# A change to a kernel

A Trainium2 kernel in Tile for eight cores. Each change is traced through the code before it is run; then its result is given, and at the end why.

## The inputs

From the reference program:

~~~python
D_MODEL = 1024
BATCH = 1
SEQ = 256
DEPTH = 2
GRID_W = 64
CTX_LEN = 256
D_FF = 2816
MIX_W = D_MODEL
A_W = MIX_W // 2
B_W = MIX_W - A_W
GMLP_GROUPS = 4
GMLP_CH = A_W // GMLP_GROUPS
GMLP_CHUNK = 128
HGRN_HEADS = 4
HGRN_K = B_W // HGRN_HEADS
HGRN_V = B_W // HGRN_HEADS
HGRN_CHUNK = 64
IN_W = 2 * A_W + 5 * B_W
N_MOD = 9
EPS = 1e-6
POS_THETA = 10000.0
kernel_name = "hybrid_gmlp_hgrn2_diffusion_trunk"
_first_inputs = setup_float32
_narrow_inputs = setup_float32
~~~

The reference program's inputs, by name, type and shape, before any split over the cores:

~~~text
x: bfloat16 [1, 256, 1024]
c: bfloat16 [1, 1024]
ctx: bfloat16 [1, 256, 1024]
c_ctx: bfloat16 [1024]
w_ada: bfloat16 [2, 1024, 9216]
b_ada: bfloat16 [2, 9216]
norm_ffn1_g: bfloat16 [2, 1024]
norm_mix_g: bfloat16 [2, 1024]
norm_ffn2_g: bfloat16 [2, 1024]
ffn1_w1: bfloat16 [2, 1024, 2816]
ffn1_w3: bfloat16 [2, 1024, 2816]
ffn1_w2: bfloat16 [2, 2816, 1024]
ffn2_w1: bfloat16 [2, 1024, 2816]
ffn2_w3: bfloat16 [2, 1024, 2816]
ffn2_w2: bfloat16 [2, 2816, 1024]
w_in: bfloat16 [2, 1024, 3584]
w_out: bfloat16 [2, 1024, 1024]
gmlp_ws: bfloat16 [2, 4, 128, 128]
gmlp_bs: bfloat16 [2, 4, 128]
gmlp_norm_g: bfloat16 [2, 512]
hgrn_lb_fwd: bfloat16 [2, 512]
hgrn_lb_bwd: bfloat16 [2, 512]
hgrn_norm_g: bfloat16 [2, 512]
norm_final_g: bfloat16 [1024]
~~~

## The kernel

This version passes the check below. Parts that the changes do not touch are left out, as marked.

~~~python
import numpy as np
import ml_dtypes
import concourse.bass as bass
from concourse import mybir
BF = mybir.dt.bfloat16
F16 = mybir.dt.float16
F32 = mybir.dt.float32
ACT = mybir.ActivationFunctionType
ALU = mybir.AluOpType
GROUPS = [list(range(8))]
ALL = ("core_a", "core_b", "hbm")
QUAD = ("core_a", "core_b")
D = 1024
FF = 352
LEVELS = [64, 32, 16, 8, 4, 2, 1]
CLAMP = -40.0
# ... lines 17 to 22 stand in the diff
        "x": s3,
        "ctx": s3,
        "norm_ffn1_g": (None, ALL),
        "norm_mix_g": (None, ALL),
        "norm_ffn2_g": (None, ALL),
        "ffn1_w1": s3,
        "ffn1_w3": s3,
        "ffn1_w2": (None, ALL, None),
        "ffn2_w1": s3,
        "ffn2_w3": s3,
        "ffn2_w2": (None, ALL, None),
        "w_out": s3,
        "gmlp_ws": (None, QUAD, None, None),
        "gmlp_bs": (None, QUAD, None),
        "gmlp_norm_g": (None, QUAD),
        "hgrn_lb_fwd": (None, QUAD),
        "hgrn_lb_bwd": (None, QUAD),
        "hgrn_norm_g": (None, QUAD),
    }
def _tables():
    n = 128
    idx = np.arange(n)
    cf = np.zeros((n, 8, n), np.float16)
    cb = np.zeros((n, 8, n), np.float16)
    mask = np.zeros((n, 2, 512), np.float32)
    for l, m in enumerate(LEVELS):
# ... lines 49 to 64 left out
        cf[:t + 1, 7, t] = 1
        cb[t:, 7, t] = 1
    for j in range(64):
        mask[j, 0, 448 + j] = 1
        mask[64 + j, 1, 448 + j] = 1
    cef = (idx[:, None] > idx[None, :]).astype(np.float16)
    ceb = (idx[:, None] < idx[None, :]).astype(np.float16)
    t16 = np.concatenate([cf.reshape(n, -1), cb.reshape(n, -1), cef, ceb], axis=1)
    tbf = mask.reshape(n, -1).astype(ml_dtypes.bfloat16)
    ident = np.eye(n, dtype=ml_dtypes.bfloat16)
    rows = np.repeat(np.arange(4), 64).astype(np.float32)
    cols = np.tile(np.arange(64), 4).astype(np.float32)
    q = D // 4
    freq = (10000.0 ** (-np.arange(q, dtype=np.float32) / q)).astype(np.float32)
    ar = rows[:, None] * freq[None]
    ac = cols[:, None] * freq[None]
    pos = np.concatenate([np.sin(ar), np.cos(ar), np.sin(ac), np.cos(ac)], axis=-1)
    pos = np.ascontiguousarray(pos.T.astype(np.float32))
    flags = np.zeros((8, 128, 2), np.float32)
    for r in range(8):
        flags[r, :, 0] = r % 2
        flags[r, :, 1] = 1 - r % 2
    return t16, tbf, ident, pos, flags
# ... lines 88 to 98 stand in the diff
        a(tmp, tmp, ACT.Ln, bias=self.one[:np_])
        a(out, tmp, ACT.Exp, scale=-1.0)
    def rsqrt(self, out, in_, n, np_=128):
        a = self.nc.scalar.activation
        a(out, in_, ACT.Ln, scale=1.0 / n, bias=self.eps[:np_])
        a(out, out, ACT.Exp, scale=-0.5)
    def exchange(self, name, parts):
        with self.tc.collective(replica_groups=GROUPS, shared_outs=[p[0] for p in parts],
                                sems=len(parts), stream=name) as cc:
            incs = []
            for sem, (dst, src, kind, pat) in zip(cc.sems, parts):
                incs.append(cc.remote_dma_broadcast_einops(dst, src, remote_sem=sem, **{kind: pat}))
            for sem, inc, p in zip(cc.sems, incs, parts):
                cc.wait_inc(sem, inc, acquire=[p[0]])
    def setup(self):
        nc, ins = self.nc, self.ins
        t16, tbf, ident, pos, flags = _tables()
        d_t16 = nc.inline_tensor(t16, name="tab16")
        d_tbf = nc.inline_tensor(tbf, name="tabbf")
        d_id = nc.inline_tensor(ident, name="tabid")
        d_pos = nc.inline_tensor(pos, name="tabpos")
        d_fl = nc.inline_tensor(flags, name="tabflags")
        nc.scalar.preload_act_table_set("natural_log_exp_and_others")
# ... lines 122 to 129 left out
        self.ones_bf = self.t([128, 128], BF, "ones_bf")
        nc.vector.memset(self.ones_bf[:], 1.0)
        self.ones_f16 = self.t([128, 1], F16, "ones_f16")
        nc.vector.memset(self.ones_f16[:], 1.0)
        self.ones8 = self.t([8, 128], F32, "ones8")
        nc.vector.memset(self.ones8[:], 1.0)
        rowsA = self.t([32, 128], BF, "rowsA")
        nc.scalar.dma_start(rowsA[0:8, :], ins["c"].rearrange("o (k p) -> (o k) p", p=128))
        nc.scalar.dma_start(rowsA[8:16, :], ins["c_ctx"].rearrange("(k p) -> k p", p=128))
        self.ident = self.t([128, 128], BF, "ident")
        nc.scalar.dma_start(self.ident[:], d_id[:, :])
        nc.scalar.dma_start(rowsA[16:18, :], ins["norm_ffn1_g"][:, :])
        nc.scalar.dma_start(rowsA[18:20, :], self.bias_rows(0, "A"))
        self.wq = []
        self.wA, self.wB, self.wC, self.w13, self.w2, self.win, self.wo = {}, {}, {}, {}, {}, {}, {}
        self.load_ada(0, "A")
        xrow = {}
        for s, nm in ((LAT, "x"), (CTX, "ctx")):
            xr = self.t([128, 2, 128], BF, f"xrow{s}")
            nc.scalar.dma_start(xr[:], ins[nm].rearrange("o (a p) f -> p (o a) f", p=128))
            xrow[s] = xr
# ... lines 151 to 153 left out
        rowsB = self.t([32, 128], BF, "rowsB")
        self.bcol = {(0, "A"): (0, 18)}
        r = 0
        for l, part, n in ((0, "B", 3), (0, "C", 4), (1, "A", 2), (1, "B", 3), (1, "C", 4)):
            nc.sync.dma_start(rowsB[r:r + n, :], self.bias_rows(l, part))
# ... lines 159 to 161 left out
        for nm in ("mix", "ffn2", "gmlp", "hgrn"):
            src = ins[f"norm_{nm}_g" if nm in ("mix", "ffn2") else f"{nm}_norm_g"]
            nc.sync.dma_start(rowsB[r:r + 2, :], src[:, :])
            self.gpos[nm] = r
            r += 2
        nb = r
        self.load_ada(0, "B")
# ... lines 169 to 171 left out
        self.phi, self.nphi = fl[:, 0:1], fl[:, 1:2]
        lbraw = self.t([128, 2, 2, 128], BF, "lbraw")
        for d, nm in enumerate(("hgrn_lb_fwd", "hgrn_lb_bwd")):
            nc.gpsimd.dma_start(lbraw[:, d], ins[nm][:, :].partition_broadcast(128))
        self.bs = self.t([128, 2, 128], BF, "bs")
        nc.gpsimd.dma_start(self.bs[:], ins["gmlp_bs"].rearrange("l o t -> (l o) t").partition_broadcast(128))
        self.gf = self.t([128, 1024], BF, "gf")
        self.load_win(0)
        self.tab16 = self.t([128, 2304], F16, "tab16")
        self.wdma(self.tab16[:], d_t16[:, :])
        self.tabbf = self.t([128, 1024], BF, "tabbf")
        self.wdma(self.tabbf[:], d_tbf[:, :])
        wsr = self.t([128, 2, 128], BF, "wsr")
        nc.sync.dma_start(wsr[:], ins["gmlp_ws"].rearrange("l o t s -> t (l o) s"))
        self.load_ada(0, "C")
        self.load_wo(0)
        self.load_w13(0, 2)
        self.load_w2(0, 2)
        self.load_ada(1, "A")
        self.load_w13(1, 1)
        self.load_ada(1, "B")
        self.load_w2(1, 1)
        self.load_win(1)
        self.load_ada(1, "C")
        self.load_wo(1)
        self.load_w13(1, 2)
        self.load_w2(1, 2)
        self.wdma(self.gf[:], ins["norm_final_g"][:].partition_broadcast(128))
        zc = self.t([16, 128], F32, "c_z")
        nc.vector.tensor_scalar(zc[:], rowsA[0:16, :], CLAMP, None, op0=ALU.max)
        tm = self.t([16, 128], F32, "c_t")
        sg = self.t([16, 128], F32, "c_s")
        self.sigma(sg[:], zc[:], tm[:], 16)
# ... lines 205 to 215 stand in the diff
        self.bcols = {0: colsA}
        self.do_ada(0, "A")
        self.x = {}
# ... lines 219 to 225 stand in the diff
            else:
# ... lines 227 to 233 stand in the diff
        z = self.t([128, 2, 128], F32, "lb_z", None, "zf")
        nc.vector.tensor_tensor(z[:], lbraw[:, :, 1, :], lbraw[:, :, 0, :], op=ALU.subtract)
        nc.vector.tensor_scalar(z[:], z[:], CLAMP, None, op0=ALU.max)
        tm2 = self.t([128, 2, 128], F32, "lb_t", None, "lt")
        self.lb = self.t([128, 2, 128], F32, "lb")
        self.sigma(self.lb[:], z[:], tm2[:])
        self.omlb = self.t([128, 2, 128], F32, "omlb")
        nc.vector.tensor_scalar(self.omlb[:], self.lb[:], -1.0, 1.0, op0=ALU.mult, op1=ALU.add)
# ... lines 242 to 248 stand in the diff
        if len(self.wq) >= 2:
            self.tc.add_manual_dep(
                ins, self.wq[-2].name,
                mybir.DependencyInfo(mybir.DependencyClass.Sync, mybir.DependencyReason.DATA),
                reason="weight loads in turn")
        self.wq.append(ins)
    def bias_rows(self, l, part):
        b, pid = self.ins["b_ada"], self.pid
        if part == "A":
            return b[l].rearrange("(j f) -> j f", f=1024)[0:2, bass.ds(pid * 128, 128)]
        n, base = {"B": (384, 2048), "C": (512, 5120)}[part]
        return b[l, bass.ds(pid * n + base, n)].rearrange("(j p) -> j p", p=128)
    def gcol(self, which, l):
        if which == "ffn1":
            return self.bcols[0][:, 16 + l:17 + l]
        c = self.gpos[which] + l
        return self.bcols[1][:, c:c + 1]
    def load_ada(self, l, part):
        src, pid = self.ins["w_ada"][l], self.pid
        if part == "A":
            w = self.t([128, 8, 256], BF, "wA")
            for j in (1, 0):
# ... lines 271 to 274 left out
        n, base = {"B": (384, 2048), "C": (512, 5120)}[part]
# ... lines 276 to 279 left out
        (self.wB if part == "B" else self.wC)[l] = w
    def load_w13(self, l, f):
        w = self.t([128, 8, 2 * FF], BF, f"w13_{f}")
        for k in range(0, 8, 4):
            for h, nm in enumerate((f"ffn{f}_w1", f"ffn{f}_w3")):
                self.wdma(w[:, k:k + 4, h * FF:(h + 1) * FF],
                          self.ins[nm][l, k * 128:(k + 4) * 128, :].rearrange("(k p) c -> p k c", p=128))
        self.w13[l, f] = w
    def load_w2(self, l, f):
        w2 = self.t([128, 3, 1024], BF, f"w2_{f}")
        src = self.ins[f"ffn{f}_w2"]
        self.wdma(w2[:, 0:2, :], src[l, 0:256, :].rearrange("(k p) c -> p k c", p=128))
        self.wdma(w2[:96, 2, :], src[l, 256:352, :])
        self.w2[l, f] = w2
    def load_win(self, l):
        w = self.t([128, 8, 896], BF, "win")
        for j, blk in enumerate((3, 4, 5, 1, 0, 2, 6)):
            self.wdma(
                w[:, :, j * 128:(j + 1) * 128],
                self.ins["w_in"][l, :, bass.ds(self.head * 128 + blk * 512, 128)].rearrange(
                    "(k p) c -> p k c", p=128))
        self.win[l] = w
    def load_wo(self, l):
        w = self.t([128, 8, 128], BF, "wo")
        self.wdma(w[:], self.ins["w_out"][l].rearrange("(k p) c -> p k c", p=128))
        self.wo[l] = w
    def do_ada(self, l, part):
        nc = self.nc
        w, n = {"A": (self.wA, 2), "B": (self.wB, 3), "C": (self.wC, 4)}[part]
        w = w[l]
        bi, off = self.bcol[l, part]
# ... lines 311 to 317 stand in the diff
                                self.bcols[bi][:, off:off + n].unsqueeze(2).broadcast_to([128, n, 2]), op=ALU.add)
        if part == "A":
            self.mods[l, part] = (None, m)
            return
        g = self.t([128, 8 * n, 2], F32, f"mods{part}{l}")
        self.exchange("mods", [(g[:].rearrange("p (r j) s -> p r (j s)", r=8), m[:].rearrange("p j s -> p (j s)"),
                                "repeat", "R p f -> S p R f")])
        own = self.t([128, n, 2], F32, f"own{part}{l}")
        nc.vector.tensor_copy(
            own[:], g[:].rearrange("p (m k) s -> p m k s", k=8)[:, :, bass.ds(self.pid, 1), :].rearrange(
                "p m o s -> p (m o) s"))
        self.mods[l, part] = (g, own)
    def mod_part(self, l, j):
        part, base = ("A", 0) if j < 2 else (("B", 2) if j < 5 else ("C", 5))
        return self.mods[l, part], j - base
    def mod_own(self, l, j, s):
        (g, own), jj = self.mod_part(l, j)
        return own[:, jj, s:s + 1]
    def mod_all(self, l, j, s):
        (g, own), jj = self.mod_part(l, j)
        return g[:, jj * 8:(jj + 1) * 8, s:s + 1]
    def sq_row(self, s):
        nc = self.nc
# ... lines 341 to 347 stand in the diff
    def gscale(self, l, site, s):
        nc = self.nc
        gs = self.t([128, 1], F32, f"gs{s}", 2)
        j = {"ffn1": 1, "mix": 4, "ffn2": 7}[site]
        nc.vector.scalar_tensor_tensor(gs[:], self.mod_own(l, j, s), 1.0, self.gcol(site, l), op0=ALU.add, op1=ALU.mult)
        return gs
    def gather_ffn(self, l, site, s):
        nc = self.nc
        shift = {"ffn1": 0, "ffn2": 6}[site]
        xs = self.t([128, 257], BF, f"xs{s}")
        with self.tc.high_priority():
            gs = self.gscale(l, site, s)
            nc.vector.tensor_copy(xs[:, 256:257], self.mod_own(l, shift, s))
            nc.vector.tensor_scalar(xs[:, 0:256], self.x[s][:], gs[:], None, op0=ALU.mult)
            row = self.sq_row(s)
            rv = self.t([128, 8, RP], BF, f"xg{s}")
            rows = self.t([8, 256], F32, f"rows{s}")
            self.exchange(f"s{s}", [
# ... lines 366 to 380 stand in the diff
            m = 128 if j < 2 else 96
            pa = []
            for h in range(2):
# ... lines 384 to 392 stand in the diff
            nc.vector.tensor_scalar(zc[:m], y1[:m], p1[:m, 256:257], CLAMP, op0=ALU.add, op1=ALU.max)
            tm = self.t([128, 256], F32, "tm_", 3)
            sg = self.t([128, 256], BF, "sg_", 3)
            self.sigma(sg[:m], zc[:m], tm[:m], m)
            y3 = self.t([128, 256], BF, "y3_", 3)
            nc.vector.tensor_tensor(y3[:m], p3[:m, :256], r[:m], op=ALU.mult)
# ... lines 399 to 404 stand in the diff
            for i in range(2):
# ... lines 406 to 412 stand in the diff
                nc.scalar.copy(dst, p[:])
            else:
# ... lines 415 to 428 stand in the diff
        self.x[s] = xn
    def mixer_bias(self, l, s):
        nc = self.nc
        sh = self.t([128, 8, 1], BF, f"shb{s}")
# ... lines 433 to 443 stand in the diff
        rows = self.t([8, 256], F32, f"rows{s}")
        with self.tc.high_priority():
            gs = self.gscale(l, "mix", s)
            nc.vector.tensor_scalar(xs[:], self.x[s][:].unsqueeze(1).broadcast_to([128, 4, 256]), gs[:], None,
                                    op0=ALU.mult)
            row = self.sq_row(s)
            nc.vector.tensor_copy(rv[:, :, 128:129], self.mod_all(l, 3, s))
            self.exchange(f"s{s}", [
# ... lines 452 to 465 stand in the diff
        w = self.win[l]
# ... lines 467 to 478 stand in the diff
        gl = self.t([128, 256], F16, f"gl{s}")
        if l == 0:
            nc.vector.tensor_copy(gl[:], lt[:])
            gsign = -1.0
        else:
            nc.vector.tensor_tensor(gate[:], gate[:], self.omlb[:].rearrange("p d k -> p (d k)"), op=ALU.mult)
            nc.vector.tensor_tensor(gate[:], gate[:], self.lb[:].rearrange("p d k -> p (d k)"), op=ALU.add)
            nc.scalar.activation(gl[:], gate[:], ACT.Ln)
# ... lines 487 to 498 stand in the diff
        dd = self.t([128, 2], F32, f"dd{s}")
        nc.scalar.activation(dd[:], pe[:, 256:258], ACT.Exp, scale=gsign)
        nc.vector.tensor_copy(usnd[:, 256:258], dd[:])
# ... lines 502 to 508 stand in the diff
        ug = self.t([128, 8, 258], BF, f"ug{s}", 2, f"rcv{s}")
        self.exchange(f"s{s}", [(ug[:], usnd[:], "repeat", "R p f -> S p R f")])
        par = self.t([128, 258], F32, f"par{s}")
# ... lines 512 to 521 stand in the diff
        co = self.t([128, 4], F32, "ctxco")
        out = []
        for d in range(2):
            first = (self.nphi, self.phi)[d]
            other = (self.phi, self.nphi)[d]
            nc.vector.scalar_tensor_tensor(co[:, 2 * d:2 * d + 1], par[:, 256 + d:257 + d], first, other,
                                           op0=ALU.mult, op1=ALU.add)
            nc.vector.scalar_tensor_tensor(co[:, 2 * d + 1:2 * d + 2], dd[:, d:d + 1], other, first,
                                           op0=ALU.mult, op1=ALU.add)
            st = self.t([128, 128], F32, f"sctx{d}")
            nc.vector.tensor_scalar(st[:], uown[:, d * 128:(d + 1) * 128], co[:, 2 * d:2 * d + 1], None, op0=ALU.mult)
            nc.vector.scalar_tensor_tensor(st[:], par[:, d * 128:(d + 1) * 128], co[:, 2 * d + 1:2 * d + 2], st[:],
                                           op0=ALU.mult, op1=ALU.add)
            out.append(st)
        return out
    def state_in(self, s, z, s0):
        nc = self.nc
        par = z["par"]
        res = []
        for d in range(2):
            first = (self.nphi, self.phi)[d]
            other = (self.phi, self.nphi)[d]
            si = self.t([128, 128], BF, f"sin{s}{d}")
            if s0 is None:
                nc.vector.tensor_scalar(si[:], par[:, d * 128:(d + 1) * 128], other, None, op0=ALU.mult)
            else:
                c = self.t([128, 1], F32, f"sinc{d}")
                nc.vector.scalar_tensor_tensor(c[:], par[:, 256 + d:257 + d], other, first, op0=ALU.mult, op1=ALU.add)
                tmp = self.t([128, 128], F32, f"sint{d}")
                nc.vector.tensor_scalar(tmp[:], par[:, d * 128:(d + 1) * 128], other, None, op0=ALU.mult)
# ... lines 552 to 564 stand in the diff
        nc.vector.tensor_tensor(y[:, 0:3], pzv[:, :, 0:128], z["rbc"].unsqueeze(1).broadcast_to([128, 3, 128]), op=ALU.mult)
        for j in range(3):
            nc.vector.tensor_scalar(y[:, j], y[:, j], pzv[:, j, 128:129], None, op0=ALU.add)
        nc.vector.tensor_copy(y[:, 3], z["zv"][:])
        a = self.t([128, 4, 128], F32, "a")
        c0 = 1.5957691216057308
        for j in (0, 3):
            nc.vector.tensor_tensor(a[:, j], y[:, j], y[:, j], op=ALU.mult)
            nc.vector.tensor_scalar(a[:, j], a[:, j], 0.044715 * c0, c0, op0=ALU.mult, op1=ALU.add)
            nc.vector.tensor_tensor(a[:, j], a[:, j], y[:, j], op=ALU.mult)
            nc.vector.tensor_scalar(a[:, j], a[:, j], CLAMP, None, op0=ALU.max)
        nc.vector.tensor_scalar(a[:, 1:3], y[:, 1:3], CLAMP, None, op0=ALU.max)
        tm = self.t([128, 4, 128], F32, "atm")
        sg = self.t([128, 4, 128], BF, "asg")
# ... lines 579 to 634 stand in the diff
        vrs = self.t([128, 1], F32, "vrs")
        self.rsqrt(vrs[:], vss[:], 128)
# ... lines 637 to 663 stand in the diff
        self.exchange("s0", [(fr[:].rearrange("p r a f -> p r (a f)"), xt[:], "repeat", "R p f -> S p R f")])
        for a in range(2):
            sq = self.t([128, 8, 128], BF, "fsq", 3, "QQ")
            ss = self.t([128, 1], F32, "fss", 2)
            nc.scalar.activation(sq[:], fr[:, :, a, :], ACT.Square, accum_out=ss[:])
            rs = self.t([128, 1], F32, "frs", 2)
            self.rsqrt(rs[:], ss[:], D)
            o = self.t([128, 1024], BF, "fo", 2, "E")
# ... lines 672 to 701 stand in the diff
~~~

## The check

Each version is built for the chip and then run in the instruction-level simulator with its race detector on. The run must end, and the outputs must be finite and agree with the reference within bounds. A version can fail by a data race, a semaphore race, a deadlock, NaN or inf, wrong values, a read of memory that it has not written, or a refusal by the build. The simulator fills memory that was never written with NaN and refuses most reads of bytes that still belong to an earlier tile. Tile gives a tile its slot at its first write; tiles of one tag take their slots in the order in which the code first writes them, while other ready work may be reordered; a deadlock over slots is found when the kernel is built.

## Change 1, to the kernel above

~~~diff
--- before.py
+++ after.py
@@ -17,6 +17,17 @@
 RP = 258
 MP = 130
 LAT, CTX = 0, 1
+ORDER = """
+C.g L.g C.u0 C.u1 C.u2 A.B0 C.d
+L.u0 L.u1 C.s L.u2 C.g C.b L.d
+C.zt L.s C.st L.g L.b C.zf C.hg L.zt C.sp C.sc0 L.st A.C0 C.sc1 L.zf C.po L.hg L.sp C.si L.sc0 L.sc1 L.po C.wo L.si C.g
+C.u0 C.u1 L.wo L.g C.u2 C.d
+L.u0 L.u1 C.s A.A1 C.g L.u2 L.d
+C.u0 C.u1 L.s C.u2 L.g A.B1 C.d
+L.u0 L.u1 C.s L.u2 C.g C.b L.d
+C.zt L.s C.st L.g L.b A.C1 L.zt L.st L.zf L.hg L.sp L.sc0 L.sc1 L.po L.si L.wo
+L.g L.u0 L.u1 L.u2 L.d L.s
+"""
 def input_shard_spec():
     s3 = (None, None, ALL)
     return {
@@ -88,11 +99,24 @@
 class K:
     def __init__(self, tc, ins, out):
         self.tc, self.nc, self.ins, self.out = tc, tc.nc, ins, out
+        self.last_pe = None
     def t(self, shape, dt, name, bufs=None, tag=None):
         kw = {} if bufs is None else {"bufs": bufs}
         return self.sb.tile(shape, dt, name=name, tag=tag or name, **kw)
     def ps(self, tag, shape=(128, 512), dt=F32):
         return self.pp[tag].tile(list(shape), dt, name=tag, tag=tag)
+    def pe(self, inst):
+        if self.last_pe is not None:
+            self.tc.add_manual_dep(
+                inst.ins, self.last_pe,
+                mybir.DependencyInfo(mybir.DependencyClass.NoSync, mybir.DependencyReason.DATA),
+                reason="PE order")
+        self.last_pe = inst.ins.name
+        return inst
+    def mm(self, *a, **kw):
+        return self.pe(self.nc.tensor.matmul(*a, **kw))
+    def tr(self, *a, **kw):
+        return self.pe(self.nc.tensor.transpose(*a, **kw))
     def sigma(self, out, z, tmp, np_=128):
         a = self.nc.scalar.activation
         a(tmp, z, ACT.Exp, scale=-1.0)
@@ -205,11 +229,11 @@
         scr = self.t([16, 128], BF, "c_o")
         nc.vector.tensor_tensor(scr[:], rowsA[0:16, :], sg[:], op=ALU.mult)
         pt = self.ps("sm", (128, 512), BF)
-        nc.tensor.transpose(pt[:, :16], scr[:], self.ident[0:16, 0:16])
+        self.tr(pt[:, :16], scr[:], self.ident[0:16, 0:16])
         self.sc = self.t([128, 8, 2], BF, "sc")
         nc.vector.tensor_copy(self.sc[:], pt[:, 0:16].rearrange("p (s k) -> p k s", s=2))
         pt = self.ps("sm", (128, 512), BF)
-        nc.tensor.transpose(pt[:, :20], rowsA[0:20, :], self.ident[0:20, 0:20])
+        self.tr(pt[:, :20], rowsA[0:20, :], self.ident[0:20, 0:20])
         colsA = self.t([128, 20], F32, "colsA")
         nc.vector.tensor_copy(colsA[:], pt[:, :20])
         self.mods = {}
@@ -219,7 +243,7 @@
         for s in (LAT, CTX):
             px = self.ps("sm", (128, 1024), BF)
             for a in range(2):
-                nc.tensor.transpose(px[:, a * 128:(a + 1) * 128], xrow[s][:, a, :], self.ident[:])
+                self.tr(px[:, a * 128:(a + 1) * 128], xrow[s][:, a, :], self.ident[:])
             xt = self.t([128, 256], F32, f"x{s}", 2)
             if s == LAT:
                 nc.vector.tensor_tensor(xt[:], px[:, :256], post[:], op=ALU.add)
@@ -227,7 +251,7 @@
                 nc.vector.tensor_copy(xt[:], px[:, :256])
             self.x[s] = xt
         pt = self.ps("sm", (128, 512), BF)
-        nc.tensor.transpose(pt[:, :nb], rowsB[0:nb, :], self.ident[0:nb, 0:nb])
+        self.tr(pt[:, :nb], rowsB[0:nb, :], self.ident[0:nb, 0:nb])
         colsB = self.t([128, 32], F32, "colsB")
         nc.vector.tensor_copy(colsB[:, :nb], pt[:, :nb])
         self.bcols[1] = colsB
@@ -242,7 +266,7 @@
         self.wsT = self.t([128, 2, 128], BF, "wsT")
         for l in range(2):
             p = self.ps("sm", (128, 1024), BF)
-            nc.tensor.transpose(p[:, :128], wsr[:, l, :], self.ident[:])
+            self.tr(p[:, :128], wsr[:, l, :], self.ident[:])
             nc.vector.tensor_copy(self.wsT[:, l, :], p[:, :128])
     def wdma(self, out, in_):
         ins = self.nc.sync.dma_start(out, in_).ins
@@ -311,7 +335,7 @@
         p = self.ps("sm")
         for j in range(n):
             for k in range(8):
-                nc.tensor.matmul(p[:, 2 * j:2 * j + 2], w[:, k, j * 128:(j + 1) * 128], self.sc[:, k, :],
+                self.mm(p[:, 2 * j:2 * j + 2], w[:, k, j * 128:(j + 1) * 128], self.sc[:, k, :],
                                  start=(k == 0), stop=(k == 7))
         m = self.t([128, n, 2], F32, f"msend{part}{l}")
         nc.vector.tensor_tensor(m[:], p[:, :2 * n].rearrange("p (j s) -> p j s", s=2),
@@ -341,7 +365,7 @@
         sq = self.t([128, 256], BF, "sq")
         nc.scalar.activation(sq[:], self.x[s][:], ACT.Square)
         p = self.ps("sm")
-        nc.tensor.matmul(p[0:1, :256], self.ones_bf[:, 0:1], sq[:], start=True, stop=True)
+        self.mm(p[0:1, :256], self.ones_bf[:, 0:1], sq[:], start=True, stop=True)
         row = self.t([1, 256], F32, f"row{s}")
         nc.vector.tensor_copy(row[:], p[0:1, :256])
         return row
@@ -366,15 +390,12 @@
                 (rv[:, :, 0:257], xs[:], "repeat", "R p f -> S p R f"),
                 (rows[:], row[:], "repeat", "R p f -> S (R p) f"),
             ])
-            p = self.ps("sm")
-            nc.tensor.matmul(p[:, :256], self.ones8[:], rows[:], start=True, stop=True)
-            r = self.t([128, 256], F32, f"rbc{s}")
-            self.rsqrt(r[:], p[:, :256], D)
-        return rv, r
+        return rv, rows
     def ffn(self, l, f, s):
         nc = self.nc
         site = f"ffn{f}"
-        rv, r = self.gather_ffn(l, site, s)
+        rv, rows = self.gather_ffn(l, site, s)
+        yield "g"
         w, w2 = self.w13[l, f], self.w2[l, f]
         hid = self.t([128, 3, 256], BF, f"hid{s}")
         for j in range(3):
@@ -384,9 +405,15 @@
                 p = self.ps("mm")
                 for k in range(8):
                     c0 = h * FF + j * 128
-                    nc.tensor.matmul(p[:m, :257], w[:, k, c0:c0 + m], rv[:, k, 0:257], start=(k == 0), stop=(k == 7))
+                    self.mm(p[:m, :257], w[:, k, c0:c0 + m], rv[:, k, 0:257], start=(k == 0), stop=(k == 7))
                 pa.append(p)
             p1, p3 = pa
+            if j == 0:
+                with self.tc.high_priority():
+                    pr = self.ps("sm")
+                    self.mm(pr[:, :256], self.ones8[:], rows[:], start=True, stop=True)
+                    r = self.t([128, 256], F32, f"rbc{s}")
+                    self.rsqrt(r[:], pr[:, :256], D)
             y1 = self.t([128, 256], BF, "y1_", 3)
             nc.vector.tensor_tensor(y1[:m], p1[:m, :256], r[:m], op=ALU.mult)
             zc = self.t([128, 256], BF, "zc_", 3)
@@ -399,6 +426,7 @@
             w3 = self.t([128, 256], BF, "w3_", 3)
             nc.vector.scalar_tensor_tensor(w3[:m], y3[:m], p3[:m, 256:257], zc[:m], op0=ALU.add, op1=ALU.mult)
             nc.vector.tensor_tensor(hid[:m, j, :], w3[:m], sg[:m], op=ALU.mult)
+            yield f"u{j}"
         snd = self.t([128, 8, 256], BF, f"asend{s}")
         for o in range(4):
             p = self.ps("mm")
@@ -406,7 +434,7 @@
                 c0 = (2 * o + i) * 128
                 for j in range(3):
                     m = 128 if j < 2 else 96
-                    nc.tensor.matmul(p[:, i * 256:(i + 1) * 256], w2[:m, j, c0:c0 + 128], hid[:m, j, :],
+                    self.mm(p[:, i * 256:(i + 1) * 256], w2[:m, j, c0:c0 + 128], hid[:m, j, :],
                                      start=(j == 0), stop=(j == 2))
             dst = snd[:, 2 * o:2 * o + 2, :].rearrange("p a b -> p (a b)")
             if o % 2 == 0:
@@ -415,14 +443,16 @@
                 nc.vector.tensor_copy(dst, p[:])
         rcv = self.t([128, 8, 256], BF, f"arecv{s}", 2, f"rcv{s}")
         self.exchange(f"s{s}", [(rcv[:], snd[:], "rearrange", "R p S f -> S p R f")])
+        yield "d"
         gate = {1: 2, 2: 8}[f]
         with self.tc.high_priority():
             gh = self.t([128, 1], F32, f"gh{s}", 2)
             nc.vector.tensor_scalar(gh[:], self.mod_own(l, gate, s), 0.5, None, op0=ALU.mult)
             p = self.ps("mm")
             for k in range(8):
-                nc.tensor.matmul(p[:, :256], self.ident[:], rcv[:, k, :], start=(k == 0), stop=(k == 7))
+                self.mm(p[:, :256], self.ident[:], rcv[:, k, :], start=(k == 0), stop=(k == 7))
             self.update(s, p[:, :256], gh[:])
+        yield "s"
     def update(self, s, psum, col):
         xn = self.t([128, 256], F32, f"x{s}", 2)
         self.nc.vector.scalar_tensor_tensor(xn[:], psum, col, self.x[s][:], op0=ALU.mult, op1=ALU.add)
@@ -433,11 +463,11 @@
         nc.vector.tensor_copy(sh[:], self.mod_all(l, 3, s))
         p = self.ps("mm")
         for k in range(8):
-            nc.tensor.matmul(p[:], sh[:, k, :].broadcast_to([128, 128]), self.win[l][:, k, 0:512], start=(k == 0), stop=(k == 7))
+            self.mm(p[:], sh[:, k, :].broadcast_to([128, 128]), self.win[l][:, k, 0:512], start=(k == 0), stop=(k == 7))
         b = self.t([128, 512], F32, f"mbias{s}")
         nc.scalar.copy(b[:], p[:])
         return b
-    def mixer_in(self, l, s, full):
+    def mixer(self, l, s, full):
         nc = self.nc
         xs = self.t([128, 4, 256], BF, "xsm", 2)
         rv = self.t([128, 8, MP], BF, f"xm{s}")
@@ -452,14 +482,15 @@
                 (rv[:, :, 0:128], xs[:].rearrange("p d (h t) -> p (d h) t", h=2), "rearrange", "R p S f -> S p R f"),
                 (rows[:], row[:], "repeat", "R p f -> S (R p) f"),
             ])
+        yield "g"
         mb = self.mixer_bias(l, s)
+        yield "b"
         p = self.ps("sm")
-        sel = (self.nphi, self.phi)
         sums = self.t([8, 128], F32, f"sums{s}")
         nc.vector.tensor_scalar(sums[:], rows[:, 0:128], self.nphi[0:8], None, op0=ALU.mult)
         nc.vector.scalar_tensor_tensor(sums[:], rows[:, 128:256], self.phi[0:8], sums[:], op0=ALU.mult, op1=ALU.add)
-        nc.tensor.matmul(p[:, 0:128], self.ones8[:], sums[:], start=True, stop=True)
-        nc.tensor.matmul(p[:, 128:129], sums[:], self.ones8[:, 0:1], start=True, stop=True)
+        self.mm(p[:, 0:128], self.ones8[:], sums[:], start=True, stop=True)
+        self.mm(p[:, 128:129], sums[:], self.ones8[:, 0:1], start=True, stop=True)
         rr = self.t([128, 129], F32, f"rm{s}")
         self.rsqrt(rr[:], p[:, 0:129], D)
         rbc, rcol = rr[:, 0:128], rr[:, 128:129]
@@ -467,12 +498,15 @@
         n = 512 if full else 384
         pt = self.ps("mm")
         for k in range(8):
-            nc.tensor.matmul(pt[:, :n], rv[:, k, 0:128], w[:, k, 0:n], start=(k == 0), stop=(k == 7))
+            self.mm(pt[:, :n], rv[:, k, 0:128], w[:, k, 0:n], start=(k == 0), stop=(k == 7))
         zf = self.t([128, 256], F32, "zf")
         nc.vector.scalar_tensor_tensor(zf[:], pt[:, 0:256], rcol, mb[:, 0:256], op0=ALU.mult, op1=ALU.add)
         nc.vector.tensor_scalar(zf[:], zf[:], CLAMP, None, op0=ALU.max)
         v = self.t([128, 128], BF, f"v{s}")
         nc.vector.scalar_tensor_tensor(v[:], pt[:, 256:384], rcol, mb[:, 256:384], op0=ALU.mult, op1=ALU.add)
+        if full:
+            zv = self.t([128, 128], BF, f"zv{s}")
+            nc.vector.scalar_tensor_tensor(zv[:], pt[:, 384:512], rcol, mb[:, 384:512], op0=ALU.mult, op1=ALU.add)
         lt = self.t([128, 256], F32, "lt")
         gate = self.t([128, 256], F32, "gate")
         self.sigma(gate[:], zf[:], lt[:])
@@ -487,12 +521,13 @@
             gsign = 1.0
         kt = self.t([128, 256], BF, f"kt{s}")
         nc.vector.tensor_scalar(kt[:], gate[:], -1.0, 1.0, op0=ALU.mult, op1=ALU.add)
+        yield "zt"
         pe = self.ps("sm")
         tail = self.tab16[:, 2048:2304]
         for d in range(2):
-            nc.tensor.matmul(pe[:, d * 128:(d + 1) * 128], tail[:, d * 128:(d + 1) * 128], gl[:, d * 128:(d + 1) * 128],
+            self.mm(pe[:, d * 128:(d + 1) * 128], tail[:, d * 128:(d + 1) * 128], gl[:, d * 128:(d + 1) * 128],
                              start=True, stop=True)
-            nc.tensor.matmul(pe[:, 256 + d:257 + d], gl[:, d * 128:(d + 1) * 128], self.ones_f16[:], start=True, stop=True)
+            self.mm(pe[:, 256 + d:257 + d], gl[:, d * 128:(d + 1) * 128], self.ones_f16[:], start=True, stop=True)
         usnd = self.t([128, 258], BF, f"usnd{s}")
         ee = self.t([128, 256], BF, "ee")
         nc.scalar.activation(ee[:], pe[:, 0:256], ACT.Exp, scale=gsign)
@@ -502,7 +537,7 @@
         nc.vector.tensor_tensor(ee[:], ee[:], kt[:], op=ALU.mult)
         pu = self.ps("sm")
         for d in range(2):
-            nc.tensor.matmul(pu[:, d * 128:(d + 1) * 128], ee[:, d * 128:(d + 1) * 128], v[:], start=True, stop=True)
+            self.mm(pu[:, d * 128:(d + 1) * 128], ee[:, d * 128:(d + 1) * 128], v[:], start=True, stop=True)
         uown = self.t([128, 256], F32, f"uown{s}")
         nc.vector.tensor_copy(usnd[:, 0:256], pu[:, 0:256])
         nc.scalar.copy(uown[:], pu[:, 0:256])
@@ -512,10 +547,12 @@
         nc.vector.tensor_copy(par[:], ug[:, bass.ds(self.partner, 1), :].rearrange("p o f -> p (o f)"))
         z = dict(rv=rv, rbc=rbc, rcol=rcol, pt=pt, mb=mb, v=v, gl=gl, kt=kt, gsign=gsign, uown=uown, par=par, dd=dd)
         if full:
-            zv = self.t([128, 128], BF, f"zv{s}")
-            nc.vector.scalar_tensor_tensor(zv[:], pt[:, 384:512], rcol, mb[:, 384:512], op0=ALU.mult, op1=ALU.add)
             z["zv"] = zv
-        return z
+        if s == CTX:
+            self.s0 = self.ctx_state(z)
+        yield "st"
+        if full:
+            yield from self.mixer_rest(l, s, z)
     def ctx_state(self, z):
         nc = self.nc
         par, uown, dd = z["par"], z["uown"], z["dd"]
@@ -552,13 +589,13 @@
                 nc.vector.scalar_tensor_tensor(si[:], s0[d][:], c[:], tmp[:], op0=ALU.mult, op1=ALU.add)
             res.append(si)
         return res
-    def mixer_rest(self, l, s, z, s0):
+    def mixer_rest(self, l, s, z):
         nc = self.nc
         w, rv = self.win[l], z["rv"]
         pz = self.ps("mm")
         for j in range(3):
             for k in range(8):
-                nc.tensor.matmul(pz[:, j * 129:(j + 1) * 129], w[:, k, 512 + j * 128:640 + j * 128], rv[:, k, 0:129],
+                self.mm(pz[:, j * 129:(j + 1) * 129], w[:, k, 512 + j * 128:640 + j * 128], rv[:, k, 0:129],
                                  start=(k == 0), stop=(k == 7))
         pzv = pz[:, :387].rearrange("p (j t) -> p j t", t=129)
         y = self.t([128, 4, 128], BF, f"y{s}")
@@ -579,56 +616,26 @@
         self.sigma(sg[:], a[:], tm[:])
         g = self.t([128, 4, 128], BF, f"g{s}")
         nc.vector.tensor_tensor(g[:], y[:], sg[:], op=ALU.mult)
+        yield "zf"
         uT, qT, ogT, vg = g[:, 0], g[:, 1], g[:, 2], g[:, 3]
         pk = self.ps("sm", (128, 1024), BF)
         for d in range(2):
-            nc.tensor.transpose(pk[:, d * 128:(d + 1) * 128], z["kt"][:, d * 128:(d + 1) * 128], self.ident[:])
+            self.tr(pk[:, d * 128:(d + 1) * 128], z["kt"][:, d * 128:(d + 1) * 128], self.ident[:])
         kT = self.t([128, 3, 128], BF, f"kT{s}")
         nc.vector.tensor_copy(kT[:, 0:2].rearrange("p a b -> p (a b)"), pk[:, 0:256])
         nc.vector.tensor_tensor(kT[:, 2], kT[:, 0], kT[:, 1], op=ALU.add)
-        Q = []
-        AA = self.t([128, 2, 512], BF, "AA", 2)
-        for d in range(2):
-            pd = self.ps("hg", (128, 1024))
+        Es = []
+        for d in range(2):
+            E = self.t([128, 8, 128], BF, "E", 2)
             for h in range(2):
-                nc.tensor.matmul(pd[:, h * 512:(h + 1) * 512], z["gl"][:, d * 128:(d + 1) * 128],
-                                 self.tab16[:, d * 1024 + h * 512:d * 1024 + (h + 1) * 512], start=True, stop=True)
-            E = self.t([128, 8, 128], BF, "E", 2)
-            nc.scalar.activation(E[:].rearrange("p a b -> p (a b)"), pd[:], ACT.Exp, scale=z["gsign"])
-            kk = self.t([128, 7, 128], BF, "KK", 2)
-            nc.vector.tensor_tensor(kk[:], E[:, 0:7], kT[:, d:d + 1].broadcast_to([128, 7, 128]), op=ALU.mult)
-            qq = self.t([128, 8, 128], BF, "QQ", 3)
-            nc.vector.tensor_tensor(qq[:], E[:], qT.unsqueeze(1).broadcast_to([128, 8, 128]), op=ALU.mult)
-            psc = self.ps("mm")
-            for i, m in enumerate(LEVELS):
-                rhs = qq[:, i].rearrange("p (b h m) -> p b h m", h=2, m=m)[:, :, 1 - d, :]
-                nc.tensor.matmul(psc[:, i * 64:(i + 1) * 64].rearrange("p (b m) -> p b m", m=m), kk[:, i], rhs,
-                                 start=True, stop=True)
-            nc.tensor.matmul(psc[:, 448:512], kT[:, 2], qT[:, d * 64:(d + 1) * 64], start=True, stop=True)
-            nc.vector.tensor_tensor(AA[:, d], psc[:], self.tabbf[:, d * 512:(d + 1) * 512], op=ALU.mult)
-            Q.append(qq)
-        po = self.ps("sm")
-        v = z["v"]
-        nc.tensor.matmul(po[:, 0:128].rearrange("p (d t) -> p d t", d=2), v[:], AA[:, :, 448:512], start=True, stop=False,
-                         skip_group_check=True)
-        for d in range(2):
-            for i, m in enumerate(LEVELS):
-                o = po[:, 0:128].rearrange("p (b h m) -> p b h m", h=2, m=m)[:, :, 1 - d, :]
-                nc.tensor.matmul(o, v[:], AA[:, d, i * 64:(i + 1) * 64].rearrange("p (b m) -> p b m", m=m),
-                                 start=False, stop=False, skip_group_check=True)
-        sin = self.state_in(s, z, s0)
-        for d in range(2):
-            nc.tensor.matmul(po[:, 0:128], sin[d][:], Q[d][:, 7, :], start=False, stop=(d == 1), skip_group_check=True)
-        osq = self.t([128, 128], BF, "osq")
-        nc.scalar.activation(osq[:], po[:, 0:128], ACT.Square)
-        pn = self.ps("sm")
-        nc.tensor.matmul(pn[:, 0:128], self.ones_bf[:], osq[:], start=True, stop=True)
-        ors = self.t([128, 128], F32, "ors")
-        self.rsqrt(ors[:], pn[:, 0:128], 128)
-        ob = self.t([128, 128], F32, "ob")
-        nc.vector.scalar_tensor_tensor(ob[:], po[:, 0:128], self.gcol("hgrn", l), ogT, op0=ALU.mult, op1=ALU.mult)
+                pd = self.ps("mm")
+                self.mm(pd[:], z["gl"][:, d * 128:(d + 1) * 128],
+                        self.tab16[:, d * 1024 + h * 512:d * 1024 + (h + 1) * 512], start=True, stop=True)
+                nc.scalar.activation(E[:, 4 * h:4 * h + 4].rearrange("p a b -> p (a b)"), pd[:], ACT.Exp,
+                                     scale=z["gsign"])
+            Es.append(E)
+        yield "hg"
         ms = self.t([128, 2, 128], BF, f"ms{s}")
-        nc.vector.tensor_tensor(ms[:, 1], ob[:], ors[:], op=ALU.mult)
         vsq = self.t([128, 128], F32, "vsq")
         vss = self.t([128, 1], F32, "vss")
         nc.scalar.activation(vsq[:], vg, ACT.Square, accum_out=vss[:])
@@ -637,27 +644,70 @@
         vn = self.t([128, 128], BF, "vn")
         nc.vector.tensor_scalar(vn[:], vg, vrs[:], None, op0=ALU.mult)
         pg = self.ps("sm")
-        nc.tensor.matmul(pg[:, 0:128], vn[:], self.wsT[:, l, :], start=True, stop=True)
+        self.mm(pg[:, 0:128], vn[:], self.wsT[:, l, :], start=True, stop=True)
         sv = self.t([128, 128], BF, "sv")
         nc.vector.scalar_tensor_tensor(sv[:], pg[:, 0:128], self.gcol("gmlp", l), self.bs[:, l, :], op0=ALU.mult, op1=ALU.add)
         nc.vector.tensor_tensor(ms[:, 0], sv[:], uT, op=ALU.mult)
+        yield "sp"
+        Q = []
+        AA = self.t([128, 2, 512], BF, "AA", 2)
+        for d in range(2):
+            E = Es[d]
+            kk = self.t([128, 7, 128], BF, "KK", 2)
+            nc.vector.tensor_tensor(kk[:], E[:, 0:7], kT[:, d:d + 1].broadcast_to([128, 7, 128]), op=ALU.mult)
+            qq = self.t([128, 8, 128], BF, "QQ", 4)
+            nc.vector.tensor_tensor(qq[:], E[:], qT.unsqueeze(1).broadcast_to([128, 8, 128]), op=ALU.mult)
+            psc = self.ps("mm")
+            for i, m in enumerate(LEVELS):
+                rhs = qq[:, i].rearrange("p (b h m) -> p b h m", h=2, m=m)[:, :, 1 - d, :]
+                self.mm(psc[:, i * 64:(i + 1) * 64].rearrange("p (b m) -> p b m", m=m), kk[:, i], rhs,
+                        start=True, stop=True)
+            self.mm(psc[:, 448:512], kT[:, 2], qT[:, d * 64:(d + 1) * 64], start=True, stop=True)
+            nc.vector.tensor_tensor(AA[:, d], psc[:], self.tabbf[:, d * 512:(d + 1) * 512], op=ALU.mult)
+            Q.append(qq)
+            yield f"sc{d}"
+        po = self.ps("mm")
+        v = z["v"]
+        self.mm(po[:, 0:128].rearrange("p (d t) -> p d t", d=2), v[:], AA[:, :, 448:512], start=True, stop=False,
+                         skip_group_check=True)
+        for d in range(2):
+            for i, m in enumerate(LEVELS):
+                o = po[:, 0:128].rearrange("p (b h m) -> p b h m", h=2, m=m)[:, :, 1 - d, :]
+                self.mm(o, v[:], AA[:, d, i * 64:(i + 1) * 64].rearrange("p (b m) -> p b m", m=m),
+                                 start=False, stop=False, skip_group_check=True)
+        yield "po"
+        sin = self.state_in(s, z, None if s == CTX else self.s0)
+        for d in range(2):
+            self.mm(po[:, 0:128], sin[d][:], Q[d][:, 7, :], start=False, stop=(d == 1), skip_group_check=True)
+        osq = self.t([128, 128], BF, "osq")
+        nc.scalar.activation(osq[:], po[:, 0:128], ACT.Square)
+        pn = self.ps("sm")
+        self.mm(pn[:, 0:128], self.ones_bf[:], osq[:], start=True, stop=True)
+        ors = self.t([128, 128], F32, "ors")
+        self.rsqrt(ors[:], pn[:, 0:128], 128)
+        ob = self.t([128, 128], F32, "ob")
+        nc.vector.scalar_tensor_tensor(ob[:], po[:, 0:128], self.gcol("hgrn", l), ogT, op0=ALU.mult, op1=ALU.mult)
+        nc.vector.tensor_tensor(ms[:, 1], ob[:], ors[:], op=ALU.mult)
         mr = self.t([128, 8, 2, 128], BF, f"mr{s}", 2, f"rcv{s}")
         self.exchange(f"s{s}", [(mr[:].rearrange("p r a t -> p r (a t)"), ms[:].rearrange("p a t -> p (a t)"), "repeat",
                                  "R p f -> S p R f")])
+        yield "si"
         wo = self.wo[l]
         p = self.ps("mm")
         for i in range(8):
             a, h = i // 4, i % 4
-            nc.tensor.matmul(p[:, :256].rearrange("p (r t) -> p r t", r=2), wo[:, i, :], mr[:, 2 * h:2 * h + 2, a, :],
+            self.mm(p[:, :256].rearrange("p (r t) -> p r t", r=2), wo[:, i, :], mr[:, 2 * h:2 * h + 2, a, :],
                              start=(i == 0), stop=(i == 7))
-        self.update(s, p[:, :256], self.mod_own(l, 5, s))
+        with self.tc.high_priority():
+            self.update(s, p[:, :256], self.mod_own(l, 5, s))
+        yield "wo"
     def final(self):
         nc = self.nc
         xb = self.t([128, 256], BF, "xfin")
         nc.vector.tensor_copy(xb[:], self.x[LAT][:])
         p = self.ps("sm", (128, 1024), BF)
         for a in range(2):
-            nc.tensor.transpose(p[:, a * 128:(a + 1) * 128], xb[:, a * 128:(a + 1) * 128], self.ident[:])
+            self.tr(p[:, a * 128:(a + 1) * 128], xb[:, a * 128:(a + 1) * 128], self.ident[:])
         xt = self.t([128, 256], BF, "xfinT")
         nc.vector.tensor_copy(xt[:], p[:, :256])
         fr = self.t([128, 8, 2, 128], BF, "fr", 2, "rcv0")
@@ -672,30 +722,29 @@
             nc.vector.scalar_tensor_tensor(o[:].rearrange("p (r f) -> p r f", r=8), fr[:, :, a, :], rs[:],
                                            self.gf[:].rearrange("p (r f) -> p r f", r=8), op0=ALU.mult, op1=ALU.mult)
             nc.sync.dma_start(self.out[0, a * 128:(a + 1) * 128, :], o[:])
+    def stream(self, s):
+        for l in range(2):
+            yield from self.ffn(l, 1, s)
+            yield from self.mixer(l, s, s == LAT or l == 0)
+            if s == LAT or l == 0:
+                yield from self.ffn(l, 2, s)
     def run(self):
         tc = self.tc
-        with tc.sbuf_pool(name="sb", bufs=1) as sb, tc.psum_pool(name="pmm", bufs=4) as pmm, \
-                tc.psum_pool(name="phg", bufs=1) as phg, tc.psum_pool(name="psm", bufs=2) as psm:
+        with tc.sbuf_pool(name="sb", bufs=1) as sb, tc.psum_pool(name="pmm", bufs=5) as pmm, \
+                tc.psum_pool(name="psm", bufs=3) as psm:
             self.sb = sb
-            self.pp = {"mm": pmm, "hg": phg, "sm": psm}
+            self.pp = {"mm": pmm, "sm": psm}
             self.setup()
-            for l in range(2):
-                last = l == 1
-                if l > 0:
-                    self.do_ada(l, "A")
-                self.do_ada(l, "B")
-                self.ffn(l, 1, CTX)
-                self.ffn(l, 1, LAT)
-                self.do_ada(l, "C")
-                zc = self.mixer_in(l, CTX, not last)
-                zl = self.mixer_in(l, LAT, True)
-                s0 = self.ctx_state(zc)
-                if not last:
-                    self.mixer_rest(l, CTX, zc, None)
-                self.mixer_rest(l, LAT, zl, s0)
-                if not last:
-                    self.ffn(l, 2, CTX)
-                self.ffn(l, 2, LAT)
+            gen = {"C": self.stream(CTX), "L": self.stream(LAT)}
+            for word in ORDER.split():
+                who, step = word.split(".")
+                if who == "A":
+                    self.do_ada(int(step[1]), step[0])
+                else:
+                    got = next(gen[who])
+                    assert got == step, (word, got)
+            for g in gen.values():
+                assert next(g, None) is None
             self.final()
 def kernel(tc, ins, outs):
     K(tc, ins, outs[0]).run()
~~~

### Trace

1. The hunks in order, without judgement.
- `ORDER`: a string of steps for streams C (context) and L (latent), plus `A.` steps for `do_ada`.
- `last_pe`, `pe`, `mm`, `tr`: every TensorE instruction gets a NoSync edge to the one coded before it.
- Setup, `do_ada`, `sq_row`: the calls become `self.tr`/`self.mm`.
- `gather_ffn` returns `rows`; the `ones8` matmul and `rsqrt` move into `ffn` at `j == 0`, tag `sm`.
- `ffn`, `mixer`, `mixer_rest` become generators. `zv` is computed in step `zt`; `ctx_state` is called inside `st` and kept in `self.s0`.
- `mixer_rest`: `pd` becomes two one-bank `mm` tiles per direction; the spatial part moves before the scores; `QQ` goes from 3 to 4 bufs; `po` moves from `sm` to `mm`.
- Pools: `mm` 4→5, `sm` 2→3, `hg` (1 buf of 2 banks) removed.
- `run` walks `ORDER`.

2. Does `ORDER` match the yields, given `assert got == step`? `ffn` yields g u0 u1 u2 d s; a full mixer yields g b zt st zf hg sp sc0 sc1 po si wo; a short mixer stops at st.
C by lines: g u0 u1 u2 d | s g b | zt st zf hg sp sc0 sc1 po si wo g | u0 u1 u2 d | s g | u0 u1 u2 d | s g b | zt st. This is ffn, full mixer, ffn, ffn, short mixer.
L: g | u0 u1 u2 d | s g b zt st zf hg sp sc0 sc1 po si | wo g | u0 u1 u2 d | s g | u0 u1 u2 d | s, full mixer | g u0 u1 u2 d s. This is ffn, mixer, ffn, ffn, mixer, ffn. Both generators are then exhausted, as `assert next(g, None) is None` needs. No `yield` stands inside a `high_priority` block.

3. Are the modulations there before use? A0 is made in setup. B0 (j 2..4) precedes C.d on line 1; its first reader is C.s on line 2 (`gate` 2). C0 (j 5..8) is on line 3 before C.wo, which reads j=5. A1 stands between C.s and C.g on line 5. B1 is on line 6, first read by C.s on line 7. C1 precedes L.wo on line 8. All keys exist when they are read.

4. PSUM space. `mm` tiles are 512 fp32 = 2048 bytes; `sm` tiles are at most 1024 bf16 = 2048 bytes. 5 + 3 = 8 banks, and the earlier 4 + 2 + 2 was also 8. No printed line still asks for `"hg"`: the only such `ps` call is deleted. An fp32 `pd` of [128, 512] is one bank and one matmul of N=512, which fits the one-bank limit in the Trainium skill's PSUM page.

5. Can slots lock up with PE fixed in code order? All PSUM tiles are first written by PE, so slot order and PE order agree.
The long holder is `po`: C.po opens it, C.si closes it, and between them stand L.hg (four `pd`) and L.sp (`sm`). One plus four is five, exactly the `mm` pool, and each `pd` is freed by its own `Exp`. L.po likewise spans C.wo, which takes one `mm`.
`pt` has its last reader, the `zv` line, in `zt`, so it is not held to `st`.
`sm`: each tile has its last reader in the same step.

6. SBUF tags shared by both streams. `E` has 2: C.hg fills both, C.sc0 and C.sc1 read them, L.hg stands after C.sc1 and C.po. `AA` has 2: L.sc0 comes after C.po and C.si. `QQ`: C's pair lives until C.si, and L.sc0 comes after that. `KK`, `zf`, `lt`, `gate`, `ee`, `a`, `atm`, `asg`, `vsq`, `vn`, `osq`, `ors`, `ob` are each consumed in the step that writes them. `y`, `g`, `kT`, `ms`, `sin`, `rm` carry `{s}`. Hence no tile of these tags waits on a reader coded after the write that needs its slot.

7. Is the context state overwritten too early? `sctx{d}` has one slot. C.st of layer 0 writes it, L.si at the end of line 3 reads it through `self.s0`; C.st of layer 1 comes on line 8, before L.si of layer 1. For C the argument is `None if s == CTX`, as the removed call passed in layer 0. The pairing is right.

8. Weight loads. Each tag has one slot and `wdma` chains to the load two back. Release against need: `w13_1` for layer 1 waits for L.u2 on line 2, is needed on line 6. `w2_1` waits for L.d on line 2. `win` waits for L.zf on line 3, is needed by C.b on line 7. `wC` waits for A.C0 on line 3, is needed on line 8. `wo` waits for L.wo on line 4. `w13_2` and `w2_2` wait for L.u2 and L.d on line 5, are needed on line 9. Loads queued behind a blocked one are all needed later than the blocker's release: A.A1 on line 5 needs `wA`, queued before `w13_1`. No cycle. In setup PE now also waits for the `wsr` transposes; its DMA stands before any load that needs a released slot.

9. Deferred `rows`. `rows{s}` has one slot; its writer is the exchange in `g`, its reader now `self.mm(pr[:, :256], self.ones8[:], rows[:], ...)` in u0. The next exchange into that tag is the same stream's next `g`, after u0; `shared_outs` names the destination tile, so its release covers the moved reader. `r` is set at `j == 0` and stays a local for j = 1, 2. `pr` follows the j=0 matmuls and precedes the DVE reads of `r`.

10. Accumulation left open. `po` starts with `start=True` over columns 0:128, then the level matmuls, then after other steps the two `sin` matmuls. The Trainium skill's PSUM page says `first_mm` clears bits only in its own bank and quadrants. `po` owns its bank until released, so starts in L.hg and L.sp land elsewhere. The bits survive.

11. Reordering inside the mixer. `E[:, 4 * h:4 * h + 4]` for h=0,1 covers blocks 0..7, matching `tab16` columns of 512 = 4×128. `ms[:, 0]` is written in `sp`, `ms[:, 1]` in `si`, and the exchange follows both. `sel` is dropped and the printed lines never read it. The local `pe` in `mixer` does not hide `self.pe`.

12. The new edges. `self.tc.add_manual_dep(inst.ins, self.last_pe, ...)` gives an instruction and a name, the form `wdma` already uses. Each edge points to earlier code, so the chain has no cycle. An edge on one engine removes no wait, since data dependencies are still tracked.

13. Tag `QQ` is now asked for with two counts: `"QQ", 4` in `mixer_rest` and `"fsq", 3, "QQ"` in `final`, an unchanged line. Before, both said 3. Shapes agree at 2048 bytes. In `final` only two `fsq` tiles are written, well after the last `qq`, so either count suffices. Whether the builder objects to differing counts is shown by no printed line; it stays an open risk, not a finding. The growth is one slot, 2 KiB per partition; the full SBUF sum cannot be formed.

14. Collectives. Both streams and `mods` keep separate stream names, and every core traces the same `ORDER`, so no core posts exchanges in another order. `rcv{s}` with 2 slots serves `arecv`, `ug`, `mr` and, for L, `fr`, each read before the second one after it.

15. Weighing. No step ended in a fault. The riskiest new access is `po` held across L.hg with exactly five `mm` banks; the line `tc.psum_pool(name="pmm", bufs=5)` and the `Exp` that frees each `pd` close it. The residual doubt is the unequal `QQ` count, which would be a refusal. Forecast: the version passes.

Verdict before the run: it passes the check (chance of passing: 71 in 100).

### Result

The version was refused by the build.

~~~text
AssertionError: In a pool, same tags must have the same bufs, align_bytes and offset, but bufs 3 != 4 or align_bytes 32 != 32 or offset None != None for QQ
~~~

## Trying a fix

Step 13 named this as an open risk. The message's 4 belongs to `qq = self.t([128, 8, 128], BF, "QQ", 4)` in `mixer_rest`, raised by the change; the differing 3 is the unchanged `fsq` line in `final`. The repair gives both lines one count, and 4 keeps what the change chose.

~~~diff
--- before.py
+++ after.py
@@ -714,5 +714,5 @@
         self.exchange("s0", [(fr[:].rearrange("p r a f -> p r (a f)"), xt[:], "repeat", "R p f -> S p R f")])
         for a in range(2):
-            sq = self.t([128, 8, 128], BF, "fsq", 3, "QQ")
+            sq = self.t([128, 8, 128], BF, "fsq", 4, "QQ")
             ss = self.t([128, 1], F32, "fss", 2)
             nc.scalar.activation(sq[:], fr[:, :, a, :], ACT.Square, accum_out=ss[:])
~~~

Both requests for `QQ` now say 4, so the assertion has nothing to compare unequal. Other shared tags agree, such as `E` 2 and 2, the `rcv` tags 2, `zf` and `lt` one. The tag's fourth slot costs 2 KiB per partition, and the whole SBUF sum cannot be formed. The refusal came before scheduling, so a slot deadlock or race in the new `ORDER` could still show; the trace found none. Chance of passing: 77 in 100.

The patched version passed the check.

The run confirms that equal counts satisfy the build and that this version ends with right outputs in the simulator; the patched version was not run on a chip. It does not show that four slots are needed. The patch cures the fault in the declarations and gives up no overlap and no part of the change. The other place, the `qq` line set back to 3, would take back the added slot, and no run tested it.

## Why change 1 failed

The deciding rule, stated by the message, is that tiles of one tag in one pool must name the same `bufs`. Both requests pass through `t` to `self.sb.tile`, so they meet in the pool `sb`, and a tile of another name that borrows the tag is bound too. Before the change these lines were protected by asking for the same count.

On a chip. The build refuses this version, so no program exists and nothing reaches a chip.

The trace in hindsight. Step 13 went wrong in its conclusion only. It found the exact pair, noted that both had said 3, and then wrote "it stays an open risk, not a finding". Its remark "so either count suffices" weighs how many tiles are live, which does not matter to a declaration.

The printed code leaned the other way. A tag's tiles share one set of slots, so two counts leave that set undefined, and the other printed tags requested more than once with an explicit count agree, such as `rcv{s}` with 2 in `arecv`, `ug`, `mr` and `fr`, and `E` with 2 in `fo`. The exact assertion is known only from the message.

Step 15 then called the `po` access the riskiest, kept this mismatch as the residual doubt and forecast a pass, though it had named the outcome exactly: "which would be a refusal". Step 6 listed the shared tags but left out the users in `final`. The patched version's pass agrees with the conclusions on slots, weights and PSUM banks.

To carry over. When a change adds a request for a tag or alters its `bufs`, `align_bytes` or `offset`, find every other request for that tag in the same pool, including tiles of another name that borrow it, and treat any differing value as a build refusal.
